# A change to a kernel

A Trainium2 kernel in raw Bass. Each change is traced through the code before it is run; then its result is given, and at the end why.

## The inputs

From the reference program:

~~~python
D_MODEL = 1024
BATCH = 1
SEQ = 512
DEPTH = 2
DEC_BATCH = 8
DEC_SEQ = 8
PAST_LEN = 4096
PAGE_SIZE = 128
D_MIX = D_MODEL
D_HALF = D_MIX // 2
LRU_HEADS = 8
LRU_HEAD_DIM = D_HALF // LRU_HEADS
LRU_CONV = 4
RG_C = 8.0
SC_CONV = 3
FFN_CONV = 3
D_FF = 2816
N_IN = 5 * D_HALF
EPS = 1e-6
kernel_name = "hybrid_rglru_shortconv_convffn_step"
_drawn_inputs = setup_inputs
def setup_inputs(seed: int = 0) -> dict:
    key = jax.random.key(seed)
    ks = iter(jax.random.split(key, 40))
    nrm = lambda shape, s: jax.random.normal(next(ks), shape, jnp.float32) * s
    d = {}
    d["x_prompt"] = nrm((BATCH, SEQ, D_MODEL), 1.0)
    d["x_sample"] = nrm((DEC_BATCH, DEC_SEQ, D_MODEL), 1.0)
    d["c_prompt"] = nrm((BATCH, D_MODEL), 1.0)
    d["c_sample"] = nrm((DEC_BATCH, D_MODEL), 1.0)
    d["state_lru_h"] = nrm((DEPTH, DEC_BATCH, D_HALF), 0.5)
    d["state_lru_conv"] = nrm((DEPTH, DEC_BATCH, LRU_CONV - 1, D_HALF), 0.5)
    d["state_sc_conv"] = nrm((DEPTH, DEC_BATCH, SC_CONV - 1, D_HALF), 0.5)
    d["state_ffn_conv"] = nrm((DEPTH, DEC_BATCH, FFN_CONV - 1, D_FF), 0.5)
    d["w_ada"] = nrm((DEPTH, D_MODEL, 6 * D_MODEL), 0.5 * D_MODEL ** -0.5)
    d["b_ada"] = nrm((DEPTH, 6 * D_MODEL), 0.01)
    d["norm1_g"] = 1.0 + nrm((DEPTH, D_MODEL), 0.01)
    d["norm2_g"] = 1.0 + nrm((DEPTH, D_MODEL), 0.01)
    d["w_in"] = nrm((DEPTH, D_MODEL, N_IN), D_MODEL ** -0.5)
    d["lru_conv_w"] = nrm((DEPTH, LRU_CONV, D_HALF), LRU_CONV ** -0.5)
    d["lru_conv_b"] = nrm((DEPTH, D_HALF), 0.01)
    d["lru_wa"] = nrm((DEPTH, LRU_HEADS, LRU_HEAD_DIM, LRU_HEAD_DIM), LRU_HEAD_DIM ** -0.5)
    d["lru_ba"] = nrm((DEPTH, D_HALF), 0.01)
    d["lru_wx"] = nrm((DEPTH, LRU_HEADS, LRU_HEAD_DIM, LRU_HEAD_DIM), LRU_HEAD_DIM ** -0.5)
    d["lru_bx"] = nrm((DEPTH, D_HALF), 0.01)
    u = jax.random.uniform(next(ks), (DEPTH, D_HALF), jnp.float32, 0.9, 0.999)
    a0 = u ** (1.0 / RG_C)
    d["lru_lambda"] = jnp.log(a0) - jnp.log1p(-a0)
    d["sc_conv_w"] = nrm((DEPTH, SC_CONV, D_HALF), SC_CONV ** -0.5)
    d["w_out"] = nrm((DEPTH, D_MIX, D_MODEL), D_MIX ** -0.5)
    d["ffn_w_up"] = nrm((DEPTH, D_MODEL, 2 * D_FF), D_MODEL ** -0.5)
    d["ffn_conv_w"] = nrm((DEPTH, FFN_CONV, D_FF), FFN_CONV ** -0.5)
    d["ffn_w_down"] = nrm((DEPTH, D_FF, D_MODEL), D_FF ** -0.5)
    d["final_g"] = 1.0 + nrm((D_MODEL,), 0.01)
    return d
def setup_inputs(seed=0):
    import zlib
    import numpy as np
    out = dict(_drawn_inputs(seed))
    spreads = {}
    factors = {'norm1_g': 3.772,
     'norm2_g': 26.719,
     'lru_ba': 43.319,
     'lru_bx': 30.467,
     'final_g': 31.062,
     'lru_conv_b': 4.554}
    for name, (base, spread) in spreads.items():
        noise = np.random.default_rng([zlib.crc32(name.encode()), seed]).standard_normal(out[name].shape)
        drawn = base * np.exp(spread * noise) if base else spread * noise
        out[name] = __import__('jax').numpy.asarray(drawn.astype(out[name].dtype))
    for name, factor in factors.items():
        out[name] = (out[name] * factor).astype(out[name].dtype)
    return out
~~~

## The kernel

This version passes the check below. Parts that the changes do not touch are left out, as marked.

~~~python
from contextlib import ExitStack
import concourse.bass as bass
from concourse import mybir
F32 = mybir.dt.float32
F32R = mybir.dt.float32r
ALU = mybir.AluOpType
ACT = mybir.ActivationFunctionType
P = 128
EPS = 1e-6
RG_C = 8.0
def hybrid_trunk_kernel(nc, a, o):
    L, D = a["w_ada"].shape[:2]
    SEQ = a["x_prompt"].shape[1]
    NB, TS = a["x_sample"].shape[:2]
    DH = a["lru_lambda"].shape[1]
    DFF = a["ffn_conv_w"].shape[2]
    HD = a["lru_wa"].shape[2]
    KX, KH, KF = D // P, DH // P, DFF // P
    HALF = (SEQ + NB * TS) // 2
    HP, HB = SEQ // 2, NB // 2
    HS = HALF - HP
    TOK = 2 * HALF
    PADS = 3
    SB0, SW = PADS + SEQ, PADS + TS
    PADW = SB0 + NB * SW
    NJ = 1 + NB
    GROUPS = [8, 8, KF - 16]
    NST_ = NB * TS
    assert (KX, KH, KF, HALF, NJ) == (8, 4, 22, 288, 9)
    V_BADA, V_N1, V_N2, V_CW, V_CB, V_BA, V_BX, V_LAM, V_SW = 0, 48, 56, 64, 80, 84, 88, 92, 96
    V_FW, V_SH, V_SLC, V_SSC, V_SF, V_SP, V_NSP, VN = 108, 174, 206, 302, 366, 718, 722, 726
    VT = [(0, 108, 4, 0), (1, 98, 4, 108), (2, 96, 4, 206), (3, 64, 4, 302),
          (4, 128, 5, 0), (5, 128, 5, 128), (6, 96, 5, 256)]
    N_LCS, N_SCS, N_HS, N_LCP, N_SCP, N_HP, N_FP, N_FS, NN = 0, 96, 160, 192, 204, 212, 216, 260, 612
    NST = [(0, 96), (96, 96), (192, 68), (260, 128), (388, 128), (516, 96)]
    NSO = [("lru_conv_s", 0, 0, 96, 0), ("sc_conv_s", 1, 0, 64, 0), ("lru_h_s", 1, 64, 32, 0),
# ... lines 37 to 39 left out
    T_CS, T_HS, T_BS, T_GL, T_WOUT = 4, 8, 12, 16, 20
    T_UP, T_DN = [28, 52, 76], [44, 68, 88]
    TL, PL = 96, 48
    MOD_SH1, MOD_G1, MOD_SH2, MOD_SC2, MOD_G2 = 0, 16, 24, 32, 40
    MOD_SC1 = 8
    with ExitStack() as ctx:
        def sb(name, shape, dt=F32):
            return ctx.enter_context(nc.sbuf_tensor(name, shape, dt))
        def sem(name):
            return ctx.enter_context(nc.semaphore(name))
        X = sb("X", [P, KX, 2, HALF])
        NH = sb("norm_hi", [P, KX, 2, HALF], F32R)
        NL = sb("norm_lo", [P, KX, 2, HALF], F32R)
        MH = sb("mid_hi", [P, 8, 2, HALF], F32R)
        ML = sb("mid_lo", [P, 8, 2, HALF], F32R)
        RAW = sb("w_raw", [P, 2, 8, 256])
        WH = sb("w_hi", [P, 2, 8, 256], F32R)
        WL = sb("w_lo", [P, 2, 8, 256], F32R)
        AW = sb("ada_w", [P, 2048])
        CT = sb("silu_c", [P, KX, 32])
        VEC = sb("vec", [P, L, VN])
        CUR = sb("vec_now", [P, VN])
        MOD = sb("mod", [P, 6 * KX, NJ])
        GS = sb("gain", [P, KX, NJ])
        BNEXT = sb("bias_next", [P, 16])
        ADS = sb("ada_rows", [P, 512])
        BLK = sb("gate_w", [P, 2, KH, P])
        IDN = sb("ident", [P, P])
        ONE = sb("ones", [P, P])
        AVG = sb("avg", [P, 1])
        EPST = sb("eps", [P, 1])
        STD = sb("std", [P, 6])
        RST = sb("rstd", [P, 6])
        FG = sb("final_gain", [P, KX])
        NS = sb("new_states", [P, NN])
        SMALL = sb("small", [P, 160])
        XTMP = sb("x_tmp", [P, 2, NST_])
        WORK = sb("work", [P, 15 * PADW])
        def wk(i):
            return WORK[:, i * PADW:(i + 1) * PADW]
        CIN = [wk(0), wk(1)]
        XC = [wk(2 + c) for c in range(KH)]
        Z = [wk(6 + c) for c in range(KH)]
        TR, TI, TT = wk(10), wk(11), wk(12)
        HID = [wk(13), wk(14)]
        UC, GE = [wk(2), wk(3)], [wk(4), wk(5)]
        ACC = wk(14)[:, 0:TOK]
        SQ = [wk(11)[:, 0:TOK], wk(12)[:, 0:TOK]]
        SQ0 = [NS[:, 0:TOK], CUR[:, 0:TOK]]
        RSS = wk(4)[:, 0:TOK]
        T1 = [wk(3)[:, 0:TOK], wk(5)[:, 0:TOK]]
        DIAG = WORK[:, 13 * PADW:13 * PADW + 6 * P].rearrange("p (i n) -> p i n", i=6)
        NSR = WORK[:, 7 * PADW:7 * PADW + 6 * P].rearrange("p (i n) -> p i n", i=6)
        XROW = WORK[:, 0:6 * D].rearrange("p (a n) -> p a n", a=6)
        VROW = WORK[:, 6 * D:6 * D + 15 * P].rearrange("p (a n) -> p a n", a=15)
        RAWF = [RAW[:, i].rearrange("p k n -> p (k n)") for i in range(2)]
        EARLY = [(AW[:], None), (RAWF[0], None), (RAWF[1], None), (WORK[:, 0:2048], None), (WORK[:, 2048:4096], None),
                 (WORK[:, 4096:6144], None), (AW[:], 0), (WORK[:, 0:2048], 3)]
        YROW = [RAW[:, i // 2].rearrange("p k n -> p (k n)")[:, (i % 2) * D:(i % 2 + 1) * D] for i in range(4)] \
            + [AW[:, 0:D], AW[:, D:2 * D]]
        PS = ctx.enter_context(nc.psum_tensor("ps", [P, 8, 512], F32))
        B_R, B_I, B_MISC, B_ADA = 4, 5, 6, 7
        def halves(t):
            return t[:, 0:TOK].rearrange("p (h n) -> p h n", h=2)
        def pr(t3):
            return t3[:, :, 0:HP]
        def sm(t3):
            return t3[:, :, HP:HALF].rearrange("p h (b t) -> p h b t", t=TS)
        def pp(t):
            return t[:, PADS:SB0].rearrange("p (h n) -> p h n", h=2)
        def spad(t):
            return t[:, SB0:PADW].rearrange("p (b n) -> p b n", b=NB)
        def sp4(t):
            return t[:, SB0:PADW].rearrange("p (h b n) -> p h b n", h=2, b=HB)[:, :, :, PADS:SW]
        def slot(s):
            return PS[:, 2 * s:2 * s + 2, 0:HALF]
        def perseq(v):
            return v.rearrange("p (h b u) -> p h b u", h=2, u=1).broadcast_to([P, 2, HB, TS])
        def token_tiles():
            return [(i, i // 2, (i % 2) * P, P) if i < 4 else (i, i - 4, HP, HS) for i in range(6)]
# ... lines 120 to 124 left out
        ada_rows_ready, ada_cols_done, mod_ready = sem("ada_rows_ready"), sem("ada_cols_done"), sem("mod_ready")
# ... lines 126 to 129 left out
        norm_f, norm_hi, norm_ready = sem("norm_f"), sem("norm_hi_ready"), sem("norm_ready")
        x_ready, sq_ready, acc_ready = sem("x_ready"), sem("sq_ready"), sem("acc_ready")
        stat_done, std_ready, diag_ready, rs_done = sem("stat_done"), sem("std_ready"), sem("diag_ready"), sem("rs_done")
        ns_ready, ns_rows, ns_out = sem("ns_ready"), sem("ns_rows"), sem("ns_out")
        dve_step, act_step, pool_step = sem("dve_step"), sem("act_step"), sem("pool_step")
        c_in, v_in, x_in, ident_ready = sem("c_in"), sem("v_in"), sem("x_in"), sem("ident_ready")
        c_cols, c_sig, c_ready, v_cols, v_ready = sem("c_cols"), sem("c_sig"), sem("c_ready"), sem("v_cols"), sem("v_ready")
        x_cols, lam_e = sem("x_cols"), sem("lam_e")
        y_gain, y_cols, y_out = sem("y_gain"), sem("y_cols"), sem("y_out")
        y_rows = [sem("y_rows_act"), sem("y_rows_dve")]
        early_full = [sem(f"early_full{k}") for k in range(KX)]
        t1_ready, rs_copied, ns_read = sem("t1_ready"), sem("rs_copied"), sem("ns_read")
        NVEC = 16 * L
        block = ctx.enter_context(nc.Block())
        def done(l, t):
            return l * TL + t + 5
        def read(l, t):
            return l * (TL // 2) + t // 2 + 2
        @block.sync
        def _(sp):
            for r, src in ((0, a["c_prompt"]), (8, a["c_sample"])):
                src = src.rearrange("b (k p) -> (b k) p", p=P)
                sp.dma_start(VROW[r:r + src.shape[0], 14, :], src).then_inc(c_in, 16)
            sp.dma_start(VROW[72:80, 14, :], a["final_g"].rearrange("(k p) -> k p", p=P)).then_inc(c_in, 16)
            sp.dma_start(XROW[:, 0:4, :], a["x_prompt"][0].rearrange("(a p) n -> p a n", p=P)).then_inc(x_in, 16)
            xs = a["x_sample"].rearrange("b t n -> (b t) n")
            for h in range(2):
                sp.dma_start(XROW[0:HS, 4 + h, :], xs[h * HS:(h + 1) * HS, :]).then_inc(x_in, 16)
            ada0 = a["w_ada"][0].rearrange("(k p) c -> k p c", p=P)
            for k, (dst, after) in enumerate(EARLY):
                if k == 3:
                    sp.wait_ge(x_cols, KX)
                if after is not None:
                    sp.wait_ge(ada_slices, after + 2)
                sp.dma_start(dst, ada0[k, :, 0:2048]).then_inc(early_full[k], 16)
            sp.wait_ge(ada_slices, 4)
            def load(p, s, src):
                src = src.rearrange("o (k p) c -> p (o k) c", p=P)
                sp.wait_ge(lo_done, p + 1)
                sp.dma_start(RAW[:, s, 0:src.shape[1], :], src).then_inc(raw_full[s], 16)
            with sp.Fori(0, L) as l:
                n = 0
                for c0 in (0, 3 * DH, 4 * DH, 2 * DH, DH):
                    for s in range(2):
                        load(l * PL + n, s, a["w_in"][bass.ds(l, 1), :, c0 + 256 * s:c0 + 256 * s + 256])
                        n += 1
                for j in range(4):
                    load(l * PL + n, j % 2, a["w_out"][bass.ds(l, 1), :, 256 * j:256 * j + 256])
                    n += 1
                for g, K in enumerate(GROUPS):
                    with sp.Fori(0, K // 2) as q:
                        for s in range(2):
                            load(l * PL + q * 2 + (n + s), s,
                                 a["ffn_w_up"][bass.ds(l, 1), :, bass.ds(q * 256 + (8 * g * P + s * DFF), 256)])
                    n += K
                    for j in range(4):
                        load(l * PL + n, j % 2,
                             a["ffn_w_down"][bass.ds(l, 1), 8 * g * P:(8 * g + K) * P, 256 * j:256 * j + 256])
                        n += 1
                assert n == PL
            ys = o["y_sample"].rearrange("b t n -> (b t) n")
            for i, h, t0, w in token_tiles():
                sp.wait_ge(y_rows[i % 2], i // 2 + 1)
                dst = o["y_prompt"][0, i * P:(i + 1) * P, :] if i < 4 else ys[h * HS:(h + 1) * HS, :]
                sp.dma_start(dst, YROW[i][0:w, :]).then_inc(y_out, 16)
            sp.wait_ge(y_out, 16 * 6)
        @block.gpsimd
        def _(pool):
            nc.gpsimd.memset(IDN[:], 0.0).then_inc(pool_step, 1)
            pool.wait_ge(pool_step, 1)
            nc.gpsimd.affine_select(out=IDN[:], in_=IDN[:], compare_op=ALU.not_equal, fill=1.0, base=0,
                                    pattern=[[-1, P]], channel_multiplier=1).then_inc(ident_ready, 1)
            nc.gpsimd.memset(ONE[:], 1.0).then_inc(ident_ready, 1)
            nc.gpsimd.memset(AVG[:], 1.0 / D).then_inc(ident_ready, 1)
            nc.gpsimd.memset(EPST[:], EPS).then_inc(ident_ready, 1)
            nc.gpsimd.memset(BLK[:], 0.0).then_inc(pool_step, 1)
            def ada_load(n, l, r, k):
                chunk = l * KX + k
                pool.wait_ge(ada_slices, n + 1)
                pool.dma_start(AW[:], a["w_ada"].rearrange("l (k p) c -> (l k) p c", p=P)
                               [bass.ds(chunk, 1), :, r * 2048:(r + 1) * 2048]
                               .rearrange("o p c -> p (o c)")).then_inc(ada_w_full, 16)
            pool.wait_ge(pool_step, 2)
            with pool.Fori(0, L) as l:
                pool.wait_ge(gate_done, l * 8 + 1)
                for m, w in enumerate(("lru_wa", "lru_wx")):
                    for q in range(2):
                        src = a[w][bass.ds(l, 1)].rearrange("o (c q) i j -> q i (o c) j", q=2)[q]
                        pool.dma_start(BLK[q * HD:(q + 1) * HD, m, :, q * HD:(q + 1) * HD], src).then_inc(blk_full, 16)
                after = l * -1 + (L - 1)
                for i, (lr, r) in enumerate(((l, 1), (l, 2), (after, 0))):
                    with pool.Fori(0, KX) as k:
                        ada_load(l * 24 + k + (8 + 8 * i), lr, r, k)
        @block.tensor
        def _(pe):
            T = nc.tensor
            pe.sem_inc(tile_done, 4)
            pe.sem_inc(ada_slices, 1)
            pe.sem_inc(gate_done, 1)
            def chunk(i, s, k, xh, xl, start, stop):
                r, c = i // 2, (i % 2) * P
                for h in range(2):
                    out = PS[:, 2 * s + h, 0:HALF]
                    T.matmul(out, WH[:, r, k, c:c + P], xh[:, k, h, :], start=start, stop=False)
                    T.matmul(out, WH[:, r, k, c:c + P], xl[:, k, h, :], start=False, stop=False)
                    last = T.matmul(out, WL[:, r, k, c:c + P], xh[:, k, h, :], start=False, stop=stop)
                return last
            def tile(pair, i, xh, xl, order, ready=None):
                if i % 2 == 0:
                    pe.wait_ge(lo_done, pair + (i // 2 + 3))
                pe.wait_ge(psum_free[i % 2], pair + (i // 2 + 1))
                for j, k in enumerate(order):
                    if ready is not None:
                        pe.wait_ge(ready[0], ready[1] + (j + 1))
                    last = chunk(i, i % 2, k, xh, xl, j == 0, j == len(order) - 1)
                last.then_inc(tile_done, 1)
# ... lines 246 to 262 left out
            def ada_slice(n, k):
                src = EARLY[k][0] if n is None else AW
                if n is None:
                    pe.wait_ge(early_full[k], 16)
                else:
                    pe.wait_ge(ada_w_full, (n - KX) * 16 + 16)
                for g in range(4):
                    last = T.matmul(PS[32 * g:32 * g + 32, B_ADA, :], CT[:, k, :], src[:, g * 512:(g + 1) * 512],
                                    start=(k == 0), stop=(k == KX - 1))
                last.then_inc(ada_slices, 1)
            def ada_turn(m):
                pe.wait_ge(ada_rows_ready, m)
                for q in range(4):
                    last = T.transpose(PS[:, B_MISC, q * P:(q + 1) * P], ADS[:, q * P:(q + 1) * P], IDN[:])
                last.then_inc(ada_cols_done, 1)
            def norm_stats(m):
                pe.wait_ge(acc_ready, m)
                for i, h, t0, w in token_tiles():
                    last = T.matmul(PS[0:w, B_ADA, i:i + 1], ACC[:, h * HALF + t0:h * HALF + t0 + w], AVG[:],
                                    start=True, stop=True)
                last.then_inc(stat_done, 1)
            def norm_spread(m):
                pe.wait_ge(diag_ready, m)
                for i, h, t0, w in token_tiles():
                    last = T.matmul(PS[:, 6 + h, t0:t0 + w], ONE[0:w, :], DIAG[0:w, i, 0:w], start=True, stop=True)
                last.then_inc(rs_done, 1)
# ... lines 289 to 300 left out
            pe.wait_ge(std_ready, 1)
            for k in range(KX):
                ada_slice(None, k)
                if k == 3:
                    pe.wait_ge(v_in, 16 * NVEC)
                    for l in range(L):
                        if l:
                            pe.wait_ge(v_ready, 2 * l)
                        for i, n, b, c in VT:
                            last = T.transpose(PS[:, b, c:c + n], VROW[0:n, 7 * l + i, :], IDN[0:n, 0:n])
# ... lines 311 to 383 left out
        @block.scalar
        def _(act):
            A = nc.scalar.activation
            act.sem_inc(ns_out, 16)
            for l in range(L):
                def rows(name):
                    return a[name][l].rearrange("(k p) -> k p", p=P)
                fs = a["state_ffn_conv"][l].rearrange("b k (c p) -> (b k c) p", p=P)
                for i, r, src in (
                        (0, V_BADA, rows("b_ada")), (0, V_N1, rows("norm1_g")), (0, V_N2, rows("norm2_g")),
                        (0, V_CW, a["lru_conv_w"][l].rearrange("k (c p) -> (k c) p", p=P)),
                        (0, V_CB, rows("lru_conv_b")), (0, V_BA, rows("lru_ba")), (0, V_BX, rows("lru_bx")),
                        (0, V_LAM, rows("lru_lambda")),
                        (0, V_SW, a["sc_conv_w"][l].rearrange("k (c p) -> (k c) p", p=P)),
                        (1, 0, a["ffn_conv_w"][l].rearrange("k (c p) -> (k c) p", p=P)),
                        (1, V_SH - V_FW, a["state_lru_h"][l].rearrange("b (c p) -> (b c) p", p=P)),
                        (2, 0, a["state_lru_conv"][l].rearrange("b k (c p) -> (b k c) p", p=P)),
                        (3, 0, a["state_sc_conv"][l].rearrange("b k (c p) -> (b k c) p", p=P)),
                        (4, 0, fs[0:128]), (5, 0, fs[128:256]), (6, 0, fs[256:352])):
                    act.dma_start(VROW[r:r + src.shape[0], 7 * l + i, :], src).then_inc(v_in, 16)
            def split(l, n, q=0):
                s = n % 2
                act.wait_ge(raw_full[s], l * (8 * PL) + q * 16 + 16 * (n // 2 + 1))
                act.wait_ge(tile_done, l * TL + q * 4 + (2 * n + 2))
                A(WH[:, s], RAW[:, s], ACT.Copy).then_inc(hi_done, 1)
            def ada_rows(m, first=False):
                act.wait_ge(ada_slices, m * 8 + 1)
                if not first:
                    act.wait_ge(ada_cols_done, m - 1)
                A(ADS[:], PS[:, B_ADA, :], ACT.Copy).then_inc(ada_rows_ready, 1)
            def std(m):
                act.wait_ge(stat_done, m)
                A(STD[:, 0:4], PS[:, B_ADA, 0:4], ACT.Sqrt, bias=EPST[:])
                A(STD[0:HS, 4:6], PS[0:HS, B_ADA, 4:6], ACT.Sqrt, bias=EPST[0:HS, :]).then_inc(std_ready, 1)
            def square(n, m, sq=SQ):
                act.wait_ge(x_ready, n + (m + 1))
                A(halves(sq[m % 2]), X[:, m], ACT.Square).then_inc(sq_ready, 1)
            def norm_round(m, n, sh):
                act.wait_ge(t1_ready, n + 1)
                A(halves(RSS), PS[:, 6:8, 0:HALF], ACT.Copy).then_inc(rs_copied, 1)
                for k in range(KX):
                    act.wait_ge(t1_ready, n + (k + 1))
                    A(pr(NH[:, k]), pr(halves(T1[k % 2])), ACT.Identity, scale=GS[:, k, 0:1], bias=MOD[:, sh + k, 0:1])
                    act.wait_ge(norm_f, n + (k + 1))
                    A(NH[:, k, :, HP:HALF], halves(HID[k % 2])[:, :, HP:HALF], ACT.Copy).then_inc(norm_hi, 1)
            act.wait_ge(c_cols, 1)
            A(SMALL[:, 0:72], PS[:, B_MISC, 0:72], ACT.Sigmoid).then_inc(c_sig, 1)
            for k in range(KX):
                square(0, k, SQ0)
            std(1)
            for l in range(L):
# ... lines 435 to 438 left out
            for l in range(L):
                A(SMALL[:, 80 + 4 * l:84 + 4 * l], VEC[:, l, V_LAM:V_LAM + 4], ACT.Abs).then_inc(act_step, 1)
            act.wait_ge(act_step, L)
            A(SMALL[:, 88:96], SMALL[:, 80:88], ACT.Exp, scale=-1.0).then_inc(lam_e, 1)
            ada_rows(1, first=True)
            with act.Fori(0, L) as l:
                split(l, 0)
                split(l, 1)
                norm_round(l * 2 + 1, l * 16, MOD_SH1)
                for c in range(KH):
                    act.wait_ge(tile_done, done(l, c))
                    if c >= 2:
                        act.wait_ge(xc_ready, l * 4 + (c - 1))
                    A(pp(CIN[c % 2]), pr(slot(c)), ACT.Copy)
                    A(sp4(CIN[c % 2]), sm(slot(c)), ACT.Copy).then_inc(psum_free[c % 2], 1)
                    if c == 1:
                        split(l, 2)
                split(l, 3)
                act.wait_ge(ns_out, l * (16 * len(NSO)) + 16)
                for c in range(KH):
                    act.wait_ge(tile_done, done(l, T_CS + c))
                    A(pp(Z[c]), pr(slot(c % 2)), ACT.Copy)
# ... lines 461 to 478 left out
                def sc_round(c):
                    act.wait_ge(psum_free[c % 2], read(l, T_BS + c))
                    A(MH[:, 4 + c], halves(HID[c % 2]), ACT.Copy).then_inc(prod_hi, 1)
# ... lines 482 to 533 left out
                for g, K in enumerate(GROUPS):
# ... lines 535 to 545 left out
                    else:
                        act.preload_act_table(ACT.Sqrt)
                        for m in range(KX):
                            square(l * 16 + 16, m)
                            if m in (1, 3):
                                split(l, nd + 2 + m // 2)
                            if m == 4:
                                act.wait_ge(ns_rows, l + 1)
                                for i, (c0, n) in enumerate(NST):
                                    A(NSR[0:n, i, :], PS[0:n, B_MISC if i < 4 else B_R, (i % 4) * P:(i % 4 + 1) * P],
                                      ACT.Copy).then_inc(ns_read, 1)
                        std(l * 2 + 3)
                        act.wait_ge(ns_read, l * 6 + 6)
                        for name, i, r, n, r0 in NSO:
                            dst = o["new_" + name][bass.ds(l, 1)]
                            dst = dst.rearrange("o b (c p) -> (o b c) p", p=P) if len(dst.shape) == 3 else \
                                dst.rearrange("o b k (c p) -> (o b k c) p", p=P)
                            act.dma_start(dst[r0:r0 + n], NSR[r:r + n, i, :]).then_inc(ns_out, 16)
                    made += K
            for i, h, t0, w in token_tiles():
                s = i % 3
                if i % 2 == 0:
                    act.wait_ge(y_cols, i + 1)
                    act.wait_ge(diag_ready, 2 * L + 1)
                    A(YROW[i][0:w].rearrange("p (b n) -> p b n", b=2), PS[0:w, 2 * s:2 * s + 2, :], ACT.Copy,
                      scale=RST[0:w, i:i + 1]).then_inc(y_rows[0], 1)
            act.wait_ge(ns_out, 16 * L * len(NSO) + 16)
        @block.vector
        def _(dve):
            V = nc.vector
            class Steps:
                base, n = 0, 0
                def __call__(self, ins):
                    ins.then_inc(dve_step, 1)
                    self.n += 1
                    dve.wait_ge(dve_step, self.base + self.n)
# ... lines 582 to 585 left out
            def split(l, n, q=0):
                s = n % 2
                dve.wait_ge(hi_done, l * PL + q * 2 + (n + 1))
                V.tensor_tensor(WL[:, s], RAW[:, s], WH[:, s].bitcast(F32), ALU.subtract).then_inc(lo_done, 1)
            def low(dst_lo, src, hi, signal):
                V.tensor_tensor(dst_lo, src, hi.bitcast(F32), ALU.subtract).then_inc(signal, 1)
            def product(row, g2, g4, src, signal):
                V.tensor_tensor(pr(halves(row)), g2, pr(src), ALU.mult)
                V.tensor_tensor(sm(halves(row)), g4, sm(src), ALU.mult).then_inc(signal, 1)
            def modulation(m, c0, bias):
                dve.wait_ge(ada_cols_done, m)
                out = MOD[:, c0:c0 + 16, :].rearrange("p (g q) j -> p g q j", g=4)
                src = PS[:, B_MISC, :].rearrange("p (q g j) -> p g q j", q=4, g=4)[:, :, :, 0:NJ]
                b = bias.rearrange("p (g q u) -> p g q u", g=4, u=1).broadcast_to([P, 4, 4, NJ])
                V.tensor_tensor(out, src, b, ALU.add).then_inc(mod_ready, 1)
            def gains(c0, v):
                step(V.tensor_scalar(GS[:], MOD[:, c0:c0 + KX, :], 1.0, None, ALU.add))
                g = CUR[:, v:v + KX].rearrange("p (k u) -> p k u", u=1).broadcast_to([P, KX, NJ])
                step(V.tensor_tensor(GS[:], GS[:], g, ALU.mult))
            def sum_square(n, m, sq=SQ):
                dve.wait_ge(sq_ready, n + (m + 1))
                if m == 0:
                    ins = V.tensor_copy(ACC, sq[0])
                else:
                    ins = V.tensor_tensor(ACC, ACC, sq[m % 2], ALU.add)
                if m < KX - 1:
                    step(ins)
                else:
                    ins.then_inc(acc_ready, 1)
            def rstd(m):
                dve.wait_ge(std_ready, m)
                step(V.reciprocal(RST[:], STD[:]))
                V.tensor_tensor(DIAG, IDN[:].rearrange("p (u n) -> p u n", u=1).broadcast_to([P, 6, P]),
                                RST[:].rearrange("p (i u) -> p i u", u=1).broadcast_to([P, 6, P]),
                                ALU.mult).then_inc(diag_ready, 1)
            def normalise(m, n, sh):
                def scaled(k):
                    rs = PS[:, 6:8, 0:HALF] if k == 0 else halves(RSS)
                    V.tensor_tensor(halves(T1[k % 2]), X[:, k], rs, ALU.mult).then_inc(t1_ready, 1)
                    dve.wait_ge(t1_ready, n + (k + 1))
                dve.wait_ge(rs_done, m)
                scaled(0)
                for k in range(KX):
                    f, t = halves(HID[k % 2]), halves(T1[k % 2])
                    V.tensor_tensor(sm(f), sm(t), perseq(GS[:, k, 1:NJ]), ALU.mult)
                    step(V.tensor_scalar(pr(f), pr(t), GS[:, k, 0:1], MOD[:, sh + k, 0:1], ALU.mult, ALU.add))
                    V.tensor_tensor(sm(f), sm(f), perseq(MOD[:, sh + k, 1:NJ]), ALU.add).then_inc(norm_f, 1)
                    if 0 < k < KX - 1:
                        scaled(k + 1)
                    dve.wait_ge(norm_hi, n + (k + 1))
                    low(NL[:, k], halves(HID[k % 2]), NH[:, k], norm_ready)
                    if k == 0:
                        dve.wait_ge(rs_copied, m)
                        scaled(1)
            def residual(wait, s, xm, mod, free, signal=None):
                dve.wait_ge(tile_done, wait)
                V.scalar_tensor_tensor(out=pr(xm), in0=pr(slot(s)), scalar=mod(0, 1), in1=pr(xm),
                                       op0=ALU.mult, op1=ALU.add)
                tmp = XTMP[:, s].rearrange("p (h b t) -> p h b t", h=2, t=TS)
                V.tensor_tensor(tmp, sm(slot(s)), perseq(mod(1, NJ)), ALU.mult).then_inc(psum_free[s], 1)
                dve.wait_ge(psum_free[s], free)
                ins = V.tensor_tensor(sm(xm), sm(xm), tmp, ALU.add)
                if signal is None:
                    step(ins)
                else:
                    ins.then_inc(signal, 1)
            def conv3(out, row, w):
                step(V.tensor_scalar(out[:, PADS:], row[:, PADS:], w(2), None, ALU.mult))
                for k in range(2):
                    ins = V.scalar_tensor_tensor(out=out[:, PADS:], in0=row[:, k + 1:PADW - 2 + k], scalar=w(k),
                                                 in1=out[:, PADS:], op0=ALU.mult, op1=ALU.add)
                    if k == 0:
                        step(ins)
                return ins
# ... lines 660 to 686 left out
                step(V.scalar_tensor_tensor(out=m0, in0=q0, scalar=2.0, in1=m0, op0=ALU.mult, op1=ALU.add))
                step(V.tensor_scalar(VEC[:, l, V_SP:V_SP + 4], m0, RG_C, None, ALU.mult))
                step(V.tensor_scalar(VEC[:, l, V_NSP:V_NSP + 4], m0, -RG_C, None, ALU.mult))
            modulation(1, MOD_SH1, VEC[:, 0, 0:16])
            dve.wait_ge(ada_slices, KX + 1)
            for row in CIN + [TR, TI]:
                step(V.memset(row[:, 0:PADS], 0.0))
            for row in Z + [TR, TI]:
                step(V.memset(spad(row)[:, :, 0:PADS], 0.0))
            before = step.n
            with dve.Fori(0, L) as l:
                step.base, step.n = l * DVE_STEPS + before, 0
                after = l * -1 + (L - 1)
                step(V.tensor_copy(CUR[:], VEC[:, bass.ds(l, 1), :].rearrange("p o n -> p (o n)")))
                dve.wait_ge(mod_ready, l * 3 + 1)
                gains(MOD_SC1, V_N1)
                split(l, 0)
                split(l, 1)
                normalise(l * 2 + 1, l * 16, MOD_SH1)
                slc = CUR[:, V_SLC:V_SLC + 96].rearrange("p (b k c) -> p b k c", k=3, c=KH)
                nlcs = NS[:, N_LCS:N_LCS + 96].rearrange("p (b k c) -> p b k c", k=3, c=KH)
# ... lines 708 to 723 left out
                    if c == 1:
                        split(l, 2)
                split(l, 3)
                dve.wait_ge(ns_out, l * (16 * len(NSO)) + 16)
                ssc = CUR[:, V_SSC:V_SSC + 64].rearrange("p (b k c) -> p b k c", k=2, c=KH)
                for c in range(KH):
                    step(V.memset(Z[c][:, 0:PADS], 0.0))
# ... lines 731 to 733 left out
                def c_times_h(c):
                    s = c % 2
                    dve.wait_ge(psum_free[s], read(l, T_CS + c))
                    dve.wait_ge(tile_done, done(l, T_HS + c))
                    V.tensor_tensor(pp(Z[c]), pp(Z[c]), pr(slot(s)), ALU.mult)
                    V.tensor_tensor(sp4(Z[c]), sp4(Z[c]), sm(slot(s)), ALU.mult).then_inc(psum_free[s], 1)
                    dve.wait_ge(psum_free[s], read(l, T_HS + c))
                    V.tensor_copy(NS[:, N_SCP:N_SCP + 8].rearrange("p (k c) -> p k c", c=KH)[:, :, c], Z[c][:, SB0 - 2:SB0])
                    V.tensor_copy(NS[:, N_SCS:N_SCS + 64].rearrange("p (b k c) -> p b k c", k=2, c=KH)[:, :, :, c],
                                  spad(Z[c])[:, :, SW - 2:SW])
                def lru_m2(c):
                    dve.wait_ge(lru_act, l * 8 + (2 * c + 1))
                    step(V.tensor_tensor(CIN[1][:, PADS:], TR[:, PADS:], TR[:, PADS:], ALU.mult))
                    V.scalar_tensor_tensor(out=TT[:, PADS:], in0=CIN[1][:, PADS:], scalar=1.0, in1=TT[:, PADS:],
                                           op0=ALU.add, op1=ALU.mult).then_inc(m2_ready, 1)
                    step(V.tensor_tensor(TI[:, PADS:], TI[:, PADS:], XC[c][:, PADS:], ALU.mult))
# ... lines 750 to 762 left out
                def short_conv(c):
                    s = c % 2
                    step(conv3(CIN[0], Z[c], lambda k: CUR[:, V_SW + 4 * k + c:V_SW + 4 * k + c + 1]))
                    dve.wait_ge(tile_done, done(l, T_BS + c))
                    product(HID[s], pp(CIN[0]), sp4(CIN[0]), slot(s), psum_free[s])
                    dve.wait_ge(prod_hi, l * 30 + (c + 1))
                    low(ML[:, 4 + c], halves(HID[s]), MH[:, 4 + c], mid_ready)
# ... lines 770 to 841 left out
                for g, K in enumerate(GROUPS):
# ... lines 843 to 869 left out
                    else:
                        V.tensor_copy(XTMP[:, 0, 0:1], NS[:, 0:1]).then_inc(ns_ready, 1)
                        dve.wait_ge(ns_ready, l + 1)
                        split(l, nd + 1)
                        for m in range(KX):
                            residual(done(l, T_DN[g] + m), m % 2, X[:, m], lambda a_, b_, m=m: MOD[:, MOD_G2 + m, a_:b_],
                                     read(l, T_DN[g] + m), x_ready)
                            if m:
                                sum_square(l * 16 + 16, m - 1)
                            if m in (1, 3):
                                split(l, nd + 2 + m // 2)
                        sum_square(l * 16 + 16, KX - 1)
                        rstd(l * 2 + 3)
                    made += K
                assert step.n == DVE_STEPS, step.n
            step.base, step.n = L * DVE_STEPS + before, 0
            for k in range(KX):
# ... lines 887 to 893 left out
UP_STEPS = 6
DVE_STEPS = 180
_OUT = ["y_prompt", "y_sample", "new_lru_h_p", "new_lru_conv_p", "new_sc_conv_p", "new_ffn_conv_p",
        "new_lru_h_s", "new_lru_conv_s", "new_sc_conv_s", "new_ffn_conv_s"]
_INS = ["x_prompt", "x_sample", "c_prompt", "c_sample", "state_lru_h", "state_lru_conv", "state_sc_conv",
# ... lines 899 to 901 left out
def kernel(**inputs):
# ... lines 903 to 907 left out
    for name in _INS:
        arrays["in_" + name] = x = np.ascontiguousarray(inputs[name])
        a[name] = nc.dram_tensor("in_" + name, x.shape, mybir.dt.from_np(x.dtype), kind="ExternalInput").ap()
    L, DB, _, DH = inputs["state_lru_conv"].shape
    DFF = inputs["state_ffn_conv"].shape[3]
# ... lines 913 to 915 left out
    for name, shape in zip(_OUT, shapes):
        o[name] = nc.dram_tensor("out_" + name, tuple(shape), F32, kind="ExternalOutput").ap()
# ... lines 918 to 921 left out
~~~

## The check

Each version is built for the chip and then run in the instruction-level simulator with its race detector on. The run must end, and the outputs must be finite and agree with the reference within bounds. A version can fail by a data race, a semaphore race, a deadlock, NaN or inf, wrong values, a read of memory that it has not written, or a refusal by the build. The simulator fills memory that was never written with NaN and refuses most reads of bytes that still belong to an earlier tile.

## Change 1, to the kernel above

~~~diff
--- before.py
+++ after.py
@@ -130,21 +130,38 @@
         norm_f, norm_hi, norm_ready = sem("norm_f"), sem("norm_hi_ready"), sem("norm_ready")
         x_ready, sq_ready, acc_ready = sem("x_ready"), sem("sq_ready"), sem("acc_ready")
         stat_done, std_ready, diag_ready, rs_done = sem("stat_done"), sem("std_ready"), sem("diag_ready"), sem("rs_done")
-        ns_ready, ns_rows, ns_out = sem("ns_ready"), sem("ns_rows"), sem("ns_out")
+        ns_ready, ns_rows, ns_out, ns_stored = sem("ns_ready"), sem("ns_rows"), sem("ns_out"), sem("ns_stored")
         dve_step, act_step, pool_step = sem("dve_step"), sem("act_step"), sem("pool_step")
-        c_in, v_in, x_in, ident_ready = sem("c_in"), sem("v_in"), sem("x_in"), sem("ident_ready")
+        c_in, x_in, ident_ready = sem("c_in"), sem("x_in"), sem("ident_ready")
         c_cols, c_sig, c_ready, v_cols, v_ready = sem("c_cols"), sem("c_sig"), sem("c_ready"), sem("v_cols"), sem("v_ready")
         x_cols, lam_e = sem("x_cols"), sem("lam_e")
         y_gain, y_cols, y_out = sem("y_gain"), sem("y_cols"), sem("y_out")
         y_rows = [sem("y_rows_act"), sem("y_rows_dve")]
         early_full = [sem(f"early_full{k}") for k in range(KX)]
+        v_in = [sem(f"v_in{l}") for l in range(L)]
         t1_ready, rs_copied, ns_read = sem("t1_ready"), sem("rs_copied"), sem("ns_read")
-        NVEC = 16 * L
+        NVEC = 16
         block = ctx.enter_context(nc.Block())
         def done(l, t):
             return l * TL + t + 5
         def read(l, t):
             return l * (TL // 2) + t // 2 + 2
+        def vectors(engine, l):
+            def rows(name):
+                return a[name][l].rearrange("(k p) -> k p", p=P)
+            fs = a["state_ffn_conv"][l].rearrange("b k (c p) -> (b k c) p", p=P)
+            for i, r, src in (
+                    (0, V_BADA, rows("b_ada")), (0, V_N1, rows("norm1_g")), (0, V_N2, rows("norm2_g")),
+                    (0, V_CW, a["lru_conv_w"][l].rearrange("k (c p) -> (k c) p", p=P)),
+                    (0, V_CB, rows("lru_conv_b")), (0, V_BA, rows("lru_ba")), (0, V_BX, rows("lru_bx")),
+                    (0, V_LAM, rows("lru_lambda")),
+                    (0, V_SW, a["sc_conv_w"][l].rearrange("k (c p) -> (k c) p", p=P)),
+                    (1, 0, a["ffn_conv_w"][l].rearrange("k (c p) -> (k c) p", p=P)),
+                    (1, V_SH - V_FW, a["state_lru_h"][l].rearrange("b (c p) -> (b c) p", p=P)),
+                    (2, 0, a["state_lru_conv"][l].rearrange("b k (c p) -> (b k c) p", p=P)),
+                    (3, 0, a["state_sc_conv"][l].rearrange("b k (c p) -> (b k c) p", p=P)),
+                    (4, 0, fs[0:128]), (5, 0, fs[128:256]), (6, 0, fs[256:352])):
+                engine.dma_start(VROW[r:r + src.shape[0], 7 * l + i, :], src).then_inc(v_in[l], 16)
         @block.sync
         def _(sp):
             for r, src in ((0, a["c_prompt"]), (8, a["c_sample"])):
@@ -167,9 +184,11 @@
                 src = src.rearrange("o (k p) c -> p (o k) c", p=P)
                 sp.wait_ge(lo_done, p + 1)
                 sp.dma_start(RAW[:, s, 0:src.shape[1], :], src).then_inc(raw_full[s], 16)
+            for s in range(2):
+                load(s, s, a["w_in"][0:1, :, 256 * s:256 * s + 256])
             with sp.Fori(0, L) as l:
-                n = 0
-                for c0 in (0, 3 * DH, 4 * DH, 2 * DH, DH):
+                n = 2
+                for c0 in (3 * DH, 4 * DH, 2 * DH, DH):
                     for s in range(2):
                         load(l * PL + n, s, a["w_in"][bass.ds(l, 1), :, c0 + 256 * s:c0 + 256 * s + 256])
                         n += 1
@@ -187,6 +206,9 @@
                              a["ffn_w_down"][bass.ds(l, 1), 8 * g * P:(8 * g + K) * P, 256 * j:256 * j + 256])
                         n += 1
                 assert n == PL
+                after = l * -1 + (L - 1)
+                for s in range(2):
+                    load(l * PL + (n + s), s, a["w_in"][bass.ds(after, 1), :, 256 * s:256 * s + 256])
             ys = o["y_sample"].rearrange("b t n -> (b t) n")
             for i, h, t0, w in token_tiles():
                 sp.wait_ge(y_rows[i % 2], i // 2 + 1)
@@ -195,6 +217,7 @@
             sp.wait_ge(y_out, 16 * 6)
         @block.gpsimd
         def _(pool):
+            pool.sem_inc(ns_stored, 1)
             nc.gpsimd.memset(IDN[:], 0.0).then_inc(pool_step, 1)
             pool.wait_ge(pool_step, 1)
             nc.gpsimd.affine_select(out=IDN[:], in_=IDN[:], compare_op=ALU.not_equal, fill=1.0, base=0,
@@ -202,6 +225,8 @@
             nc.gpsimd.memset(ONE[:], 1.0).then_inc(ident_ready, 1)
             nc.gpsimd.memset(AVG[:], 1.0 / D).then_inc(ident_ready, 1)
             nc.gpsimd.memset(EPST[:], EPS).then_inc(ident_ready, 1)
+            for l in range(1, L):
+                vectors(pool, l)
             nc.gpsimd.memset(BLK[:], 0.0).then_inc(pool_step, 1)
             def ada_load(n, l, r, k):
                 chunk = l * KX + k
@@ -220,6 +245,14 @@
                 for i, (lr, r) in enumerate(((l, 1), (l, 2), (after, 0))):
                     with pool.Fori(0, KX) as k:
                         ada_load(l * 24 + k + (8 + 8 * i), lr, r, k)
+                pool.wait_ge(ns_read, l * 6 + 6)
+                for name, i, r, n, r0 in NSO:
+                    dst = o["new_" + name][bass.ds(l, 1)]
+                    dst = dst.rearrange("o b (c p) -> (o b c) p", p=P) if len(dst.shape) == 3 else \
+                        dst.rearrange("o b k (c p) -> (o b k c) p", p=P)
+                    pool.dma_start(dst[r0:r0 + n], NSR[r:r + n, i, :]).then_inc(ns_out, 16)
+                pool.wait_ge(ns_out, l * (16 * len(NSO)) + 16 * len(NSO))
+                pool.sem_inc(ns_stored, 1)
         @block.tensor
         def _(pe):
             T = nc.tensor
@@ -301,9 +334,9 @@
             pe.wait_ge(std_ready, 1)
             for k in range(KX):
                 ada_slice(None, k)
-                if k == 3:
-                    pe.wait_ge(v_in, 16 * NVEC)
+                if k == 2:
                     for l in range(L):
+                        pe.wait_ge(v_in[l], 16 * NVEC)
                         if l:
                             pe.wait_ge(v_ready, 2 * l)
                         for i, n, b, c in VT:
@@ -384,23 +417,7 @@
         @block.scalar
         def _(act):
             A = nc.scalar.activation
-            act.sem_inc(ns_out, 16)
-            for l in range(L):
-                def rows(name):
-                    return a[name][l].rearrange("(k p) -> k p", p=P)
-                fs = a["state_ffn_conv"][l].rearrange("b k (c p) -> (b k c) p", p=P)
-                for i, r, src in (
-                        (0, V_BADA, rows("b_ada")), (0, V_N1, rows("norm1_g")), (0, V_N2, rows("norm2_g")),
-                        (0, V_CW, a["lru_conv_w"][l].rearrange("k (c p) -> (k c) p", p=P)),
-                        (0, V_CB, rows("lru_conv_b")), (0, V_BA, rows("lru_ba")), (0, V_BX, rows("lru_bx")),
-                        (0, V_LAM, rows("lru_lambda")),
-                        (0, V_SW, a["sc_conv_w"][l].rearrange("k (c p) -> (k c) p", p=P)),
-                        (1, 0, a["ffn_conv_w"][l].rearrange("k (c p) -> (k c) p", p=P)),
-                        (1, V_SH - V_FW, a["state_lru_h"][l].rearrange("b (c p) -> (b c) p", p=P)),
-                        (2, 0, a["state_lru_conv"][l].rearrange("b k (c p) -> (b k c) p", p=P)),
-                        (3, 0, a["state_sc_conv"][l].rearrange("b k (c p) -> (b k c) p", p=P)),
-                        (4, 0, fs[0:128]), (5, 0, fs[128:256]), (6, 0, fs[256:352])):
-                    act.dma_start(VROW[r:r + src.shape[0], 7 * l + i, :], src).then_inc(v_in, 16)
+            vectors(act, 0)
             def split(l, n, q=0):
                 s = n % 2
                 act.wait_ge(raw_full[s], l * (8 * PL) + q * 16 + 16 * (n // 2 + 1))
@@ -419,15 +436,16 @@
                 act.wait_ge(x_ready, n + (m + 1))
                 A(halves(sq[m % 2]), X[:, m], ACT.Square).then_inc(sq_ready, 1)
             def norm_round(m, n, sh):
-                act.wait_ge(t1_ready, n + 1)
-                A(halves(RSS), PS[:, 6:8, 0:HALF], ACT.Copy).then_inc(rs_copied, 1)
                 for k in range(KX):
                     act.wait_ge(t1_ready, n + (k + 1))
+                    if k == 1:
+                        A(halves(RSS), PS[:, 6:8, 0:HALF], ACT.Copy).then_inc(rs_copied, 1)
                     A(pr(NH[:, k]), pr(halves(T1[k % 2])), ACT.Identity, scale=GS[:, k, 0:1], bias=MOD[:, sh + k, 0:1])
                     act.wait_ge(norm_f, n + (k + 1))
                     A(NH[:, k, :, HP:HALF], halves(HID[k % 2])[:, :, HP:HALF], ACT.Copy).then_inc(norm_hi, 1)
             act.wait_ge(c_cols, 1)
             A(SMALL[:, 0:72], PS[:, B_MISC, 0:72], ACT.Sigmoid).then_inc(c_sig, 1)
+            act.preload_act_table(ACT.Sqrt)
             for k in range(KX):
                 square(0, k, SQ0)
             std(1)
@@ -440,10 +458,10 @@
                 A(SMALL[:, 80 + 4 * l:84 + 4 * l], VEC[:, l, V_LAM:V_LAM + 4], ACT.Abs).then_inc(act_step, 1)
             act.wait_ge(act_step, L)
             A(SMALL[:, 88:96], SMALL[:, 80:88], ACT.Exp, scale=-1.0).then_inc(lam_e, 1)
+            split(0, 0)
+            split(0, 1)
             ada_rows(1, first=True)
             with act.Fori(0, L) as l:
-                split(l, 0)
-                split(l, 1)
                 norm_round(l * 2 + 1, l * 16, MOD_SH1)
                 for c in range(KH):
                     act.wait_ge(tile_done, done(l, c))
@@ -454,7 +472,7 @@
                     if c == 1:
                         split(l, 2)
                 split(l, 3)
-                act.wait_ge(ns_out, l * (16 * len(NSO)) + 16)
+                act.wait_ge(ns_stored, l + 1)
                 for c in range(KH):
                     act.wait_ge(tile_done, done(l, T_CS + c))
                     A(pp(Z[c]), pr(slot(c % 2)), ACT.Copy)
@@ -549,18 +567,15 @@
                             square(l * 16 + 16, m)
                             if m in (1, 3):
                                 split(l, nd + 2 + m // 2)
+                            if m == 6:
+                                split(l, PL)
                             if m == 4:
                                 act.wait_ge(ns_rows, l + 1)
                                 for i, (c0, n) in enumerate(NST):
                                     A(NSR[0:n, i, :], PS[0:n, B_MISC if i < 4 else B_R, (i % 4) * P:(i % 4 + 1) * P],
                                       ACT.Copy).then_inc(ns_read, 1)
                         std(l * 2 + 3)
-                        act.wait_ge(ns_read, l * 6 + 6)
-                        for name, i, r, n, r0 in NSO:
-                            dst = o["new_" + name][bass.ds(l, 1)]
-                            dst = dst.rearrange("o b (c p) -> (o b c) p", p=P) if len(dst.shape) == 3 else \
-                                dst.rearrange("o b k (c p) -> (o b k c) p", p=P)
-                            act.dma_start(dst[r0:r0 + n], NSR[r:r + n, i, :]).then_inc(ns_out, 16)
+                        split(l, PL + 1)
                     made += K
             for i, h, t0, w in token_tiles():
                 s = i % 3
@@ -569,7 +584,6 @@
                     act.wait_ge(diag_ready, 2 * L + 1)
                     A(YROW[i][0:w].rearrange("p (b n) -> p b n", b=2), PS[0:w, 2 * s:2 * s + 2, :], ACT.Copy,
                       scale=RST[0:w, i:i + 1]).then_inc(y_rows[0], 1)
-            act.wait_ge(ns_out, 16 * L * len(NSO) + 16)
         @block.vector
         def _(dve):
             V = nc.vector
@@ -620,7 +634,7 @@
                                 ALU.mult).then_inc(diag_ready, 1)
             def normalise(m, n, sh):
                 def scaled(k):
-                    rs = PS[:, 6:8, 0:HALF] if k == 0 else halves(RSS)
+                    rs = PS[:, 6:8, 0:HALF] if k < 2 else halves(RSS)
                     V.tensor_tensor(halves(T1[k % 2]), X[:, k], rs, ALU.mult).then_inc(t1_ready, 1)
                     dve.wait_ge(t1_ready, n + (k + 1))
                 dve.wait_ge(rs_done, m)
@@ -630,13 +644,12 @@
                     V.tensor_tensor(sm(f), sm(t), perseq(GS[:, k, 1:NJ]), ALU.mult)
                     step(V.tensor_scalar(pr(f), pr(t), GS[:, k, 0:1], MOD[:, sh + k, 0:1], ALU.mult, ALU.add))
                     V.tensor_tensor(sm(f), sm(f), perseq(MOD[:, sh + k, 1:NJ]), ALU.add).then_inc(norm_f, 1)
-                    if 0 < k < KX - 1:
+                    if k < KX - 1:
+                        if k == 1:
+                            dve.wait_ge(rs_copied, m)
                         scaled(k + 1)
                     dve.wait_ge(norm_hi, n + (k + 1))
                     low(NL[:, k], halves(HID[k % 2]), NH[:, k], norm_ready)
-                    if k == 0:
-                        dve.wait_ge(rs_copied, m)
-                        scaled(1)
             def residual(wait, s, xm, mod, free, signal=None):
                 dve.wait_ge(tile_done, wait)
                 V.scalar_tensor_tensor(out=pr(xm), in0=pr(slot(s)), scalar=mod(0, 1), in1=pr(xm),
@@ -687,21 +700,21 @@
                 step(V.scalar_tensor_tensor(out=m0, in0=q0, scalar=2.0, in1=m0, op0=ALU.mult, op1=ALU.add))
                 step(V.tensor_scalar(VEC[:, l, V_SP:V_SP + 4], m0, RG_C, None, ALU.mult))
                 step(V.tensor_scalar(VEC[:, l, V_NSP:V_NSP + 4], m0, -RG_C, None, ALU.mult))
+            split(0, 0)
+            split(0, 1)
             modulation(1, MOD_SH1, VEC[:, 0, 0:16])
             dve.wait_ge(ada_slices, KX + 1)
             for row in CIN + [TR, TI]:
                 step(V.memset(row[:, 0:PADS], 0.0))
             for row in Z + [TR, TI]:
                 step(V.memset(spad(row)[:, :, 0:PADS], 0.0))
+            step(V.tensor_copy(CUR[:], VEC[:, 0, :]))
+            dve.wait_ge(mod_ready, 1)
+            gains(MOD_SC1, V_N1)
             before = step.n
             with dve.Fori(0, L) as l:
                 step.base, step.n = l * DVE_STEPS + before, 0
                 after = l * -1 + (L - 1)
-                step(V.tensor_copy(CUR[:], VEC[:, bass.ds(l, 1), :].rearrange("p o n -> p (o n)")))
-                dve.wait_ge(mod_ready, l * 3 + 1)
-                gains(MOD_SC1, V_N1)
-                split(l, 0)
-                split(l, 1)
                 normalise(l * 2 + 1, l * 16, MOD_SH1)
                 slc = CUR[:, V_SLC:V_SLC + 96].rearrange("p (b k c) -> p b k c", k=3, c=KH)
                 nlcs = NS[:, N_LCS:N_LCS + 96].rearrange("p (b k c) -> p b k c", k=3, c=KH)
@@ -724,7 +737,7 @@
                     if c == 1:
                         split(l, 2)
                 split(l, 3)
-                dve.wait_ge(ns_out, l * (16 * len(NSO)) + 16)
+                dve.wait_ge(ns_stored, l + 1)
                 ssc = CUR[:, V_SSC:V_SSC + 64].rearrange("p (b k c) -> p b k c", k=2, c=KH)
                 for c in range(KH):
                     step(V.memset(Z[c][:, 0:PADS], 0.0))
@@ -871,6 +884,9 @@
                         V.tensor_copy(XTMP[:, 0, 0:1], NS[:, 0:1]).then_inc(ns_ready, 1)
                         dve.wait_ge(ns_ready, l + 1)
                         split(l, nd + 1)
+                        step(V.tensor_copy(CUR[:], VEC[:, bass.ds(after, 1), :].rearrange("p o n -> p (o n)")))
+                        dve.wait_ge(mod_ready, l * 3 + 4)
+                        gains(MOD_SC1, V_N1)
                         for m in range(KX):
                             residual(done(l, T_DN[g] + m), m % 2, X[:, m], lambda a_, b_, m=m: MOD[:, MOD_G2 + m, a_:b_],
                                      read(l, T_DN[g] + m), x_ready)
@@ -878,8 +894,11 @@
                                 sum_square(l * 16 + 16, m - 1)
                             if m in (1, 3):
                                 split(l, nd + 2 + m // 2)
+                            if m == 6:
+                                split(l, PL)
                         sum_square(l * 16 + 16, KX - 1)
                         rstd(l * 2 + 3)
+                        split(l, PL + 1)
                     made += K
                 assert step.n == DVE_STEPS, step.n
             step.base, step.n = L * DVE_STEPS + before, 0
~~~

### Trace

1. The hunks, in order.
 - Semaphores: `ns_stored` is new, `v_in` becomes one per layer, `NVEC` becomes 16, and `vectors(engine, l)` is a helper writing VROW.
 - SP: weight loads 0 and 1 leave the loop. Each layer now ends with `load(l * PL + (n + s), ...)` from `w_in[after]`.
 - Pool: `sem_inc(ns_stored, 1)`, layer 1's vectors, and the NSR stores with a wait on `ns_out`.
 - PE: the vector transposes move from k == 3 to k == 2, with a per-layer wait.
 - ACT: vectors for layer 0 only, a Sqrt preload, RSS copied at k == 1, splits 0 and 1 moved out, splits PL and PL+1 added, NSR stores removed.
 - DVE: `scaled(1)` reads PSUM, the `rs_copied` wait moves, the splits move, and the CUR copy and `gains` move to the last FFN group.

2. `vectors`. The list has nine rows into column 0, two into 1, one each into 2 and 3, and three for `fs`: 16 transfers, so 256 = 16 * NVEC per layer. PE waits for that whole total on each `v_in[l]`. The Trainium skill (DMA) says only the full count shows that all data landed; here all 16 must finish to reach 256. The waits close it. VROW occupies WORK 6144 to 8063, clear of EARLY (0 to 6143).

3. Does PE at k == 2 block anything? By then `ada_slices` is 1 + 3 = 4, which SP's `sp.wait_ge(ada_slices, 4)` needs. The wait `v_ready >= 2` for l = 1 depends on layer 0's vector columns being copied, which comes before the new splits on ACT and DVE. EARLY k = 7 wants `ada_slices` 5, after the transposes. No cycle appears in the printed lines.

4. Weight pipeline. Load p waits `lo_done >= p + 1`. Per layer the numbers are n = 2..49, 48 loads, PL = 48. For l = 0: prologue 0, 1; body 2..47; tail 48, 49. For l = 1: 50..95, then 96, 97. ACT's `split(0, 48)` waits `raw_full[0] >= 16 * 25 = 400`, the 25th load of slot 0, which is load 48. For l = 1 it waits 384 + 400 = 784, load 96. Counts agree. `after` is 1, then 0, in range both times.

5. May WH[0] be overwritten at m == 6? ACT waits `tile_done >= 2*48 + 2 = 98`, which with the initial 4 is tiles 0..93. Weight 46 served tiles 92 and 93. `split(l, 49)` waits 100, tiles through 95. DVE waits `hi_done >= 49` and 50; ACT has made 2 + 46 before them. At l = 1 the wait is 97, after 96 made. WL is ordered behind the same waits. The next layer's `first_quad` asks `lo_done >= 48 + 3 = 51`; the PE starting offset of 2 plus 49 splits meets it.

6. Order of m == 6. ACT's `square(6)` needs `residual(6)`; DVE then reaches `split(l, PL)` after `sum_square(5)`, which needs square 5 only. Load 48 needs `lo_done` 49, split 46, made at m == 1; load 49 needs split 47, at m == 3. `split(l, PL + 1)` follows `std` on ACT and `rstd` on DVE, and neither of those waits for it. No deadlock.

7. RAW becomes YROW at the end. Could ACT write YROW[2] in RAW[1] while DVE's last split reads it? `diag_ready` 2L+1 comes before that split, so it does not close this. ACT also waits `y_cols`, for transposes fed by `y_gain`, which DVE makes after the loop, behind the split on a strict FIFO queue. The middle of that chain is partly left out; the names and order support it. ACT itself waited for `raw_full` of loads 96 and 97, so no load lands later.

8. Stores moved to Pool. Pool starts `ns_stored` at 1; layer 0 passes. After layer 0, Pool waits `ns_read >= 6`, issues all NSO stores, waits `ns_out` for the full 16 * len(NSO), then makes `ns_stored` 2, which layer 1's ACT and DVE want before touching Z over NSR. The removed `act.sem_inc(ns_out, 16)` took its offset with it in every printed wait. The final wait is Pool's own for l = 1. Pool's next-layer gate loads now follow the stores, but `ns_read` comes from ACT at m == 4 and needs nothing later from Pool.

9. CUR and GS moved early. In the last group, DVE waits `ns_ready`, raised by its own tensor_copy behind all FFN convolutions, before `split(l, nd+1)`, so its own CUR reads are over. GS was last read by ACT in the second norm, and DVE waited `norm_hi` for all eight. `mod_ready >= l*3 + 4` is 4, then 7: one initial plus three a layer. No `modulation` call is printed between there and the loop's end, and the old loop head needed the same count. MOD_G2 (40..47) is untouched by rows 0..15. Three steps left the loop head and three entered: `DVE_STEPS` stays 180, and `before` grows by 3 automatically.

10. `normalise` and `norm_round`. DVE does scaled(0), k = 0 work, scaled(1) from PSUM, and waits `t1_ready` n+2. ACT meanwhile does NH for k = 0, then at n+2 copies RSS, so the two engines' reads of banks 6 and 7 do not overlap. DVE waits `rs_copied >= m` at k == 1 before scaled(2) reads RSS. T1[0] is rewritten there only after `norm_hi` n+1, waited in k = 0. No cycle.

11. Does PE write banks 6 and 7 before ACT's later RSS copy? Formerly `norm_ready` n+1 followed the copy through `norm_hi`; now the copy can come after `norm_ready` n+1. ACT reads `slot(c)` for c = 0..3 in the first quad, and slot 3 is banks 6 and 7. The Trainium skill (PSUM) says a TensorE write beside a ScalarE read in one bank and quadrant collides. Whether `first_quad` or `up_quad` waits `rs_copied`, or takes slot 3 late, is left out. This stays open.

12. Weighing. The weight counts, store handshake, step total and early CUR copy close on printed lines. The riskiest access is ACT's RSS copy of banks 6 and 7; against DVE it closes by `act.wait_ge(t1_ready, n + (k + 1))` at k == 1. Against PE it depends on unprinted quad lines; were they to rely on `norm_ready` alone, a PSUM race would be the failure. No failure follows from the printed lines, so a pass is the likelier forecast, with a race as the main risk.

Verdict before the run: it passes the check (chance of passing: 64 in 100).

### Result

The version passed the check.

## Why change 1 passed

A near version deadlocked:

~~~text
DeadlockException: Deadlock detected!
simulate(): machine quiescent with 31 timeline(s) still parked — deadlock:
  Core 0: DVE waits for ACT, ACT waits for DVE.
  The program has branches, so an instruction said to be still to come may never run.
  Core 0: DVE is stuck at I-7242 (TensorTensor, kernel.py:603): hi_done (Sem105) is 49 and must be >= 50. ACT I-4503 (Activation, kernel.py:425) adds 1 on each pass of its loop, and ACT is stuck in that loop at I-5185; 33 more instructions would add to it.
  Core 0: ACT 
~~~

From that version to this one:

~~~diff
--- before.py
+++ after.py
@@ -893,6 +893,8 @@
                             if m:
                                 sum_square(l * 16 + 16, m - 1)
-                            if m in (1, 3, 6):
+                            if m in (1, 3):
                                 split(l, nd + 2 + m // 2)
+                            if m == 6:
+                                split(l, PL)
                         sum_square(l * 16 + 16, KX - 1)
                         rstd(l * 2 + 3)
~~~

The version passed. Its most fragile place is the new m == 6 branch, where DVE's split of a weight waits for ACT's split of the same weight. `split(l, n)` on DVE waits `hi_done` for l * PL + n + 1, and ACT adds one per split. At m == 6 ACT calls `split(l, PL)`, number 48, making `hi_done` 49 in layer 0; its `split(l, PL + 1)` comes only after `std`.

In the near version DVE used `if m in (1, 3, 6)` with `split(l, nd + 2 + m // 2)`. The line that sets nd is not printed; it is 44 by the code, since the last group's four `ffn_w_down` loads of a layer are numbers 44 to 47. So m == 6 gave number 49, not 48, and a wait for 50. The message shows this: `hi_done` is 49 and must be >= 50.

ACT then needs `x_ready` for `square` at m == 7, which DVE signals only from its next `residual`. The message says that ACT waits for DVE, but the print does not describe I-5185, so that this wait is the one on `x_ready` is likely, from the code. The separate `if m == 6: split(l, PL)` on DVE asks for 49, which ACT's own split number 48 supplies, and number 49 follows `rstd`.

The rule, from the code: both engines must take the same split numbers in an order that leaves no wait on a later split.

The trace in hindsight. The forecast was right. Step 6 decided it, with step 5's "DVE waits `hi_done` >= 49 and 50; ACT has made 2 + 46 before them": 48 splits, then number 48 makes 49. 

Step 5's "PE starting offset of 2" rests on a `lo_done` increment that is not printed; SP's waits for loads 0 and 1 imply the 2, but not the engine, which by the code is DVE, not PE. Step 7's chain through `y_gain` is partly unprinted, and step 9 leans on left-out `modulation` calls. Step 11 left open PE writing banks 6 and 7 beside ACT's RSS copy. The result settles that no conflict was reported in the simulator; it settles nothing about the chip.

To carry over. When work that two engines share by number is moved to new loop indices, evaluate each engine's index formula at the added trip, and check that both name the same item before either engine's next wait on the other.
